# A change to a kernel

A Trainium2 kernel in raw Bass. Each change is traced through the code before it is run; then its result is given, and at the end why.

## The inputs

From the reference program:

~~~python
D_MODEL = 1024
BATCH = 1
SEQ = 256
DEPTH = 2
HEAD_DIM = 64
MEM_HEADS = 4
MEM_WIDTH = MEM_HEADS * HEAD_DIM
SB_HEADS = (D_MODEL - MEM_WIDTH) // (2 * HEAD_DIM)
MOBA_HEADS = SB_HEADS
SB_WIDTH = SB_HEADS * HEAD_DIM
MOBA_WIDTH = MOBA_HEADS * HEAD_DIM
MIX_WIDTH = SB_WIDTH + MOBA_WIDTH + MEM_WIDTH
IN_COLS = 4 * SB_WIDTH + 4 * MOBA_WIDTH + 2 * MEM_WIDTH
MEM_LEN = 256
SB_BLOCK = 128
MOBA_BLOCK = 256
MOBA_TOPK = 3
MOBA_Q_CHUNK = 64
ROPE_THETA = 500000.0
ROPE_DIMS = HEAD_DIM // 4
NORM_EPS = 1e-6
NEG_INF = -1e30
DEPTH_2 = 1
BLOCK = 128
N_META = 16
META_PAD = BLOCK - N_META
WINDOW = 128
ROPE_THETA_2 = 10000.0
RMS_EPS = 1e-6
NEG_INF_2 = -1e30
SWA_Q_HEADS = 16
SWA_KV_HEADS = 4
SWA_GROUP = SWA_Q_HEADS // SWA_KV_HEADS
SWA_WIDTH = SWA_Q_HEADS * HEAD_DIM
DIFF_HEADS = 8
DIFF_V_DIM = 2 * HEAD_DIM
DIFF_WIDTH = DIFF_HEADS * DIFF_V_DIM
D_FF = ((8 * D_MODEL // 3 + 255) // 256) * 256
QA_COLS = SWA_Q_HEADS * HEAD_DIM
KA_COLS = SWA_KV_HEADS * HEAD_DIM
def setup_inputs(seed=0):
    out = dict(first_inputs(seed))
    for name, value in second_inputs(seed + 1).items():
        if name != "x":
            out[name + "_2"] = value
    return out
def setup_inputs(seed=0):
    import zlib
    import numpy as np
    out = dict(_drawn_inputs(seed))
    spreads = {}
    factors = {'norm_g': 3.161,
     'mem_norm_g': 8.0,
     'attn_sink_2': 64.0,
     'diff_subln_gain_2': 3.383,
     'post_mix_gain_2': 3.394,
     'pre_ffn_gain_2': 3.45,
     'post_ffn_gain_2': 16.605}
    for name, (base, spread) in spreads.items():
        noise = np.random.default_rng([zlib.crc32(name.encode()), seed]).standard_normal(out[name].shape)
        drawn = base * np.exp(spread * noise) if base else spread * noise
        out[name] = __import__('jax').numpy.asarray(drawn.astype(out[name].dtype))
    for name, factor in factors.items():
        out[name] = (out[name] * factor).astype(out[name].dtype)
    return out
~~~

## The kernel

This version passes the check below. Parts that the changes do not touch are left out, as marked.

~~~python
import math
from contextlib import ExitStack
import numpy as np
import concourse.bass as bass
from concourse import mybir
F32 = mybir.dt.float32
F32R = mybir.dt.float32r
BF16 = mybir.dt.bfloat16
ACT = mybir.ActivationFunctionType
ALU = mybir.AluOpType
AX = mybir.AxisListType
P = 128
D = 1024
T = 256
NT = T // P
KC = D // P
DEPTH = 2
DH = 64
MEM_HEADS = 4
MEMW = MEM_HEADS * DH
SBW = (D - MEMW) // 2
ROPE1 = DH // 4
THETA1, THETA2 = 500000.0, 10000.0
EPS = 1e-6
NEG = -1e30
META = 16
KVH = 4
QA, KA, VA = 1024, 256, 256
QB = KB = VB = 1024
IN2 = QA + KA + VA + QB + KB + VB + 2 * D
DIFF_HEADS = 8
DFF = ((8 * D // 3 + 255) // 256) * 256
LAMBDA_INIT = 0.8 - 0.6 * math.exp(-0.3 * 0)
SCALE = DH ** -0.5
NSLOT = 5
NRAW = 4
UK = 2
NSTAGE = 3
NGAIN = 2
SMALL_BANK = 6
SMALL = 6
SPLIT_AHEAD = 3
SPLIT_LAST = ("diff", "mb", "wo", "bswa", "mkv")
C_ID, C_TRI, C_ONE = 0, 128, 256
C_COS1 = 384
C_SIN1 = C_COS1 + NT * ROPE1
C_COS2 = C_SIN1 + NT * ROPE1
C_SIN2 = C_COS2 + NT * DH
C_COSM = C_SIN2 + NT * DH
C_SINM = C_COSM + DH
C_END = C_SINM + DH
B_ID, B_SB, B_LOW, B_UP, B_END = 0, 128, 256, 384, 512
# ... lines 53 to 57 left out
    def angles(pos, theta, dims):
        inv = np.float32(theta) ** (-np.arange(dims // 2, dtype=np.float32) * np.float32(2.0)
                                    / np.float32(dims))
        a = pos.astype(np.float32)[:, None] * inv.astype(np.float32)[None, :]
        c, s = np.cos(a.astype(np.float64)), np.sin(a.astype(np.float64))
        return np.concatenate([c, c], 1), np.concatenate([-s, s], 1)
# ... lines 64 to 74 left out
KINDS = {
# ... lines 76 to 82 left out
    def __init__(self):
        self.groups, self.steps, self.units = [], [], []
        self.bank_user = {}
        self.count = dict.fromkeys(("attn", "evac_act", "evac_dve", "jobs", "softs", "sbs", "outs", "batches",
                                    "his", "gated", "roped", "pts", "blends", "norms", "rstd", "norm_done",
                                    "groups", "silus", "turns", "halves"), 0)
    def next(self, name, n=1):
        self.count[name] += n
        return self.count[name]
    def group(self, kind, banks, units, **kw):
        g = dict(kind=kind, banks=banks, t_done=[], free=[], **kw)
        if kind in KINDS:
            g["ga"] = self.next("attn") - 1
            g["by"] = "evac_act"
        elif kind == "mkv":
            g["by"] = "evac_act"
        else:
            g["by"] = None if kind in ("wo2", "fout") else "evac_dve"
        g["prev"] = [self.bank_user.get(b) for b in banks]
        for t, b in enumerate(banks):
            self.bank_user[b] = (g, t)
        g["units"] = [dict(loads=loads, operand=operand, chunks=chunks, g=g, first=(n == 0),
                           last=(n == len(units) - 1))
                      for n, (chunks, loads, operand) in enumerate(units)]
        self.groups.append(g)
        return g
SLOTS = {
# ... lines 110 to 125 left out
    for what, places in SLOTS[g["kind"]].items():
# ... lines 127 to 137 left out
def lay_out(timeline):
    due, steps = {}, []
    clock = 0.0
    order = []
    for what, arg in timeline:
        if what in ("unit", "unit_a") or (what == "unit_b" and arg["g"]["kind"] == "metakv"):
            order.append(arg)
    begun = ended = split = 0
    held = len(order)
    def splits(most=len(order)):
        nonlocal split
        while split < min(most, held) and split < begun + SPLIT_AHEAD and split < ended + NSLOT:
            steps.append(("split", order[split]))
            split += 1
    def part(name, u):
        nonlocal clock, begun, ended
        g = u["g"]
        tile = 0 if name == "unit" or g["kind"] == "metakv" else 1
        if tile == 0:
            assert order[begun] is u
            begun += 1
        steps.append((name, u))
        if name == "unit_end":
            assert order[ended] is u
            ended += 1
        if g["kind"] not in SPLIT_LAST:
            splits()
        if u["last"] and (g["by"] or g["kind"] == "gates"):
            steps.append(("evac", dict(g=g, t=tile)))
            if g["kind"] in ("mb", "swa", "diff") and tile == 1:
                steps.append(("rope", dict(g=g)))
        if u["last"] and g["kind"] in KINDS and name == "unit_end":
            for at, some in attention_slots(g).items():
                due.setdefault(clock + 0.5 + at, []).extend(some)
        clock += 0.5
        for k in sorted(k for k in due if k <= clock):
            steps.extend(due.pop(k))
        if g["kind"] in SPLIT_LAST:
            splits()
    for what, arg in timeline:
        if what == "splits":
            splits(arg)
        elif what == "hold":
            held = arg
        elif what == "unit":
            if arg["g"]["kind"] != "metakv":
                part("unit", arg)
# ... lines 185 to 197 left out
def number(pl, steps):
    slot_dmas = [0] * NRAW
    reader = {}
# ... lines 201 to 210 left out
    gate_before = {}
    def ring(s, free, of=""):
        n = len(ring_free)
        s[of + "bank"] = SMALL_BANK + n % 2
        s[of + "bank_free"] = ring_free[n - 2] if n >= 2 else None
        ring_free.append(free)
    for what, s in steps:
        g = s.get("g") if isinstance(s, dict) else None
        if what in ("unit", "unit_end"):
            tile = 0 if what == "unit" or g["kind"] == "metakv" else 1
            for c in range(*s["chunks"]):
                reader[(s["operand"] if s["operand"] != "f" else "m", c % KC, tile)] = s
            if what == "unit_end":
                s["ended"] = True
            if s["last"]:
                if tile or g["kind"] == "metakv":
                    g["t_done"].append(("unit_used", s["u"] + 1))
                else:
                    g["t_done"].append(("group_done", pl.next("groups")))
        elif what == "split":
            u = len(pl.units)
            s["u"], s["slot"], s["raw"] = u, u % NSLOT, u % NRAW
            slot_dmas[s["raw"]] += 16 * sum(1 if load[1] == 1 else UK for load in s["loads"])
            s["landed"] = slot_dmas[s["raw"]]
            s["width"] = sum(reps * width for _, reps, _, _, _, _, width in s["loads"])
# ... lines 236 to 305 left out
        elif what in ("norm", "addnorm", "metanorm"):
# ... lines 307 to 326 left out
        if what in ("turn_norm", "turn_meta", "turn_f", "turn_mix"):
# ... lines 328 to 345 left out
def make_plan(W):
    pl = Plan()
    line = []
    def cols(w, rows, *ranges):
        return (w, rows, ranges)
    def add(gi):
        line.extend(("unit", u) for u in gi["units"])
    def units_of(loads_of, operand):
        return [((c, c + UK), loads_of(c), operand) for c in range(0, KC, UK)]
    def norm(what="norm", **kw):
        N = dict(**kw)
        return [(what, dict(norm=N, t=t)) for t in range(1 if what == "metanorm" else NT)]
    def norm_turns(source, dest, t):
        return [("turn_norm", dict(source=source, dest=dest, t=t, c=c)) for c in range(0, KC, 4)]
    def half(N, g, t):
        return ("half", dict(norm=N[0][1]["norm"], g=g, t=t))
    w1 = [W["w_in"][layer] for layer in range(DEPTH)]
    pairs = 0
    def banks():
        nonlocal pairs
        pairs += 1
        return (0, 1) if pairs % 2 else (2, 3)
    def memory_norm():
        return (norm(source="mem", dest="mem_n"),
                [turn for t in range(NT) for turn in norm_turns("mem_n", "m", t)])
    def memory_keys(layer, extra):
        g = pl.group("mkv", banks(), units_of(
            lambda c: [(0, 1, W["w_mem_kv"][layer], c, 0, 0, 2 * MEMW)], "m"), layer=layer)
        side(g, extra)
        return ("turn_mk", dict(mkv=g))
    def side(gi, extra):
        for n, u in enumerate(gi["units"]):
            line.append(("unit", u))
            line.extend(extra.get(n, []))
    def head_group(layer, kind, p, where=None):
        base = {"sb": 0, "mb": 4 * SBW, "mem": 8 * SBW}[kind]
        if kind == "mem":
            def loads(c):
                return [(0, 1, w1[layer], c, base, 0, 512)]
            mix = [("mix", 6), ("mix", 7)]
        else:
            def loads(c):
                return [(0, 4, w1[layer], c, base + p * P, SBW, P)]
            mix = [("mix", {"sb": 0, "mb": 3}[kind] + p)]
        return pl.group(kind, where or banks(), units_of(loads, "h"), layer=layer, pair=p, mix=mix)
    def meta_group(n):
        c0 = ([QA] + [QA + KA + VA + QB + k * 512 for k in range(4)])[n]
        return pl.group("metakv", (2 + n % 2,), units_of(lambda c: [(0, 1, W["w_in_2"], c, c0, 0, 512)],
                                                         "ms"), n=n)
    def with_meta(gi, n, extra):
        for i, (u, m) in enumerate(zip(gi["units"], meta_group(n)["units"])):
            line.append(("unit", u))
            line.append(("unit", m))
            line.extend(extra.get(i, []))
    for layer in range(DEPTH):
        if layer == 0:
            first = norm(source="x", dest="xn")
            line.extend([first[0], ("splits", 1)])
            line.extend(norm_turns("xn", "h", 0))
            line.extend([first[1], ("hold", 2), ("splits", 2)])
            mem_norm, turns = memory_norm()
            units = head_group(layer, "sb", 0)["units"]
            line.append(("unit_a", units[0]))
            line.extend(norm_turns("xn", "h", 1) + [("hold", 10 ** 6)])
            line.append(("unit_a", units[1]))
            line.extend(("unit_b", u) for u in units[:2])
            line.extend(("unit", u) for u in units[2:])
# ... lines 413 to 430 left out
        outs = [pl.group("wo", banks() if layer == 0 else ((2, 3), (0, 1))[n], units_of(
            lambda c, n=n: [(0, 1, W["w_out"][layer], c, n * 512, 0, 512)], "mix"),
            layer=layer, n=n) for n in range(2)]
        a, b = (o["units"] for o in outs)
        for us in (a, b):
            us[2]["chunks"], us[3]["chunks"] = us[3]["chunks"], us[2]["chunks"]
            us[2]["loads"], us[3]["loads"] = us[3]["loads"], us[2]["loads"]
        line.extend(("unit", u) for u in a[:3] + b[:3])
# ... lines 439 to 442 left out
            line.append(after[0])
            line.extend(("unit_b", u) for u in (a[3], b[3]))
            turn_keys = memory_keys(layer + 1, {0: [after[1]], 2: norm_turns("xn", "h", 0), 3: norm_turns("xn", "h", 1)})
        else:
            final, after = norm(source="x", dest="x"), norm(source="x", dest="xn")
            line.append(final[0])
            line.extend(("unit_b", u) for u in (a[3], b[3]))
            side(meta_group(4), {0: [after[0], final[1]]})
            line.extend(norm_turns("xn", "h", 0))
            line.append(after[1])
    w2 = W["w_in_2"]
    for kv in range(KVH):
        def loads(c, kv=kv):
            return [(0, 1, w2, c, kv * 256, 0, 256), (256, 2, w2, c, QA + kv * DH, KA, DH)]
        g = pl.group("swa", (0, 1), units_of(loads, "h"), kv=kv, mix=[("mix", 2 * kv), ("mix", 2 * kv + 1)])
        if kv == 0:
            line.extend(("unit_a", u) for u in g["units"][:3])
            line.extend(norm_turns("xn", "h", 1))
            line.append(("unit_a", g["units"][3]))
            line.extend(("unit_b", u) for u in g["units"])
        else:
            add(g)
    for d in range(DIFF_HEADS):
        def loads(c, d=d):
            return [(0, 3, w2, c, QA + KA + VA + d * P, QB, P)]
        add(pl.group("diff", (0, 1), units_of(loads, "h"), d=d, mix=[("m", d)]))
# ... lines 469 to 471 left out
    for n in range(4):
        g = pl.group("gates", (0, 1), units_of(
            lambda c, n=n: [(0, 1, w2, c, IN2 - 2 * D + n * 512, 0, 512)], "h"), n=n)
        side(g, {2: [("flush", None), ("settle", None)]} if n == 0 else
             {1: [("gate_swa", dict(n=n - 1))]} if n < 3 else {3: [("tables", None)]})
    bd = [pl.group("bdiff", (2, 3) if n == 0 else (4, 5), units_of(
        lambda c, n=n: [(0, 1, W["w_branch_diff_2"], c, n * 512, 0, 512)], "m"), n=n)
# ... lines 479 to 481 left out
    wo2 = [pl.group("wo2", (n, 2 + n), units_of(
        lambda c, n=n: [(0, 1, W["w_out_2"], c, n * 512, 0, 512)], "mix"), n=n) for n in range(2)]
    a, b = (g["units"] for g in wo2)
    line.extend(("unit", u) for u in a[:2])
    for t in range(NT):
        line.append(norm_turns("xn", "mix", t)[1])
    line.extend(("unit", u) for u in b[:2])
    post, pre = norm("addnorm"), norm(source="x", dest="xn")
    for t, name in enumerate(("unit_a", "unit_b")):
        for g, units in zip(wo2, (a, b)):
            line.extend((name, u) for u in units[2:])
            line.append(half(post, g, t))
        if t == 0:
            line.extend([post[0], pre[0]])
    line.extend(norm_turns("xn", "h", 0) + [post[1]])
    nf = DFF // 256
    fin = []
    for j in range(nf):
        def loads(c, j=j):
            return [(0, 2, W["w_ffn_in_2"], c, j * 256, DFF, 256)]
        fin.append((j, units_of(loads, "h")))
    fo = [pl.group("fout", (n, 2 + n), [], n=n) for n in range(2)]
    def outs_of(j):
        return [dict(loads=[(0, 1, W["w_ffn_out_2"], 2 * j, n * 512, 0, 512)],
                     operand="f", chunks=(2 * j, 2 * j + UK), g=fo[n],
                     first=(j == 0), last=(j == nf - 1)) for n in range(2)]
    for j, us in fin:
        g = pl.group("ffn", (4, 5), us, j=j)
        if j == 0:
            line.extend(("unit_a", u) for u in g["units"][:2])
            line.append(pre[1])
            line.extend(("unit_a", u) for u in g["units"][2:])
            line.extend(norm_turns("xn", "h", 1))
            line.extend(("unit_b", u) for u in g["units"])
        else:
            line.extend(("unit", u) for u in g["units"][:2])
            line.append(("turn_f", dict(j=j - 1, f=last_g)))
            line.extend(("unit", u) for u in g["units"][2:])
            if j < nf - 1:
                line.extend(("unit", u) for u in outs_of(j - 1))
        last_g = g
    line.append(("tables", None))
    held = outs_of(nf - 2)
    line.extend(("unit_a", u) for u in held)
    line.append(("turn_f", dict(j=nf - 1, f=last_g)))
    last_outs = outs_of(nf - 1)
# ... lines 528 to 534 left out
    pl.steps = lay_out(line)
    number(pl, pl.steps)
    return pl
def build(nc, A, out):
    W = dict(w_in=[A["w_in"][i] for i in range(DEPTH)], w_mem_kv=[A["w_mem_kv"][i] for i in range(DEPTH)],
             w_out=[A["w_out"][i] for i in range(DEPTH)])
    for name in ("w_in_2", "w_branch_swa_2", "w_branch_diff_2", "w_out_2", "w_ffn_in_2", "w_ffn_out_2"):
        W[name] = A[name][0]
    pl = make_plan(W)
    U, STEPS = pl.units, pl.steps
    cf_dram = nc.inline_tensor(constant_tables(), name="const_f32").ap()
    ctx = ExitStack()
    with ctx:
        def sb(name, shape, dt=F32):
            return ctx.enter_context(nc.sbuf_tensor(name, shape, dt))
        def sem(name):
            return ctx.enter_context(nc.semaphore(name))
        psum = ctx.enter_context(nc.psum_tensor("psum", [P, 8, 512], F32))
        cf = sb("cf", [P, C_END])
        cb = sb("cb", [P, B_END], BF16)
        raw = sb("raw", [P, NRAW, UK, 512])
        w_hi = sb("w_hi", [P, NSLOT, UK, 512], F32R)
        w_lo = sb("w_lo", [P, NSLOT, UK, 512], F32R)
        x = sb("x", [P, NT, D])
        xn = sb("xn", [P, NT, D])
        gates = sb("gates", [P, NT, 2 * D])
        S_hi = {"h": sb("h_hi", [P, KC, T], F32R), "m": sb("m_hi", [P, KC, T], F32R),
                "mix": sb("mix_hi", [P, KC, T], F32R)}
        S_lo = {"h": sb("h_lo", [P, KC, T], F32R), "m": sb("m_lo", [P, KC, T], F32R),
                "mix": sb("mix_lo", [P, KC, T], F32R)}
        S_hi["f"], S_lo["f"] = S_hi["m"], S_lo["m"]
        gain = sb("gain", [P, NGAIN, D])
        stage = sb("stage", [P, NSTAGE, NT, 512])
        mkv = sb("mkv", [P, NT, 2 * MEMW])
        km_t = sb("km_t", [P, 2, T])
        sgate = sb("sgate", [P, 2, NT, 256])
        gtmp = sb("gtmp", [P, NT, 256])
        qk = sb("qk", [P, 2, 784])
        probs = sb("probs", [P, 4, NT, 272])
        p_t = sb("p_t", [P, 2, 512])
        p_tm = sb("p_tm", [P, 2, NT * P])
        meta_s = sb("meta_s", [P, KC, 3 * META], F32R)
        o_st = sb("o_st", [P, 2, NT, 256])
        sbt = sb("sbt", [P, 2, 384])
        rtmp = sb("rtmp", [P, 2, 5 * DH])
        stats = sb("stats", [P, 4, 8])
        rec = sb("rec", [P, 4, 4])
        nstat = sb("nstat", [P, 32])
# ... lines 583 to 586 left out
        sil = gtmp
        eps_col = sb("eps_col", [P, 1])
        hsum = sb("hsum", [P, 4])
        hstat = sb("hstat", [P, 32])
        gflat = gates[:].rearrange("p t d -> p (t d)")
        mem_v = gflat[:, 0:NT * D].rearrange("p (t d) -> p t d", t=NT)
        mem_n = gflat[:, NT * D:2 * NT * D].rearrange("p (t d) -> p t d", t=NT)
        meta_v = gflat[0:META, 0:D]
# ... lines 595 to 598 left out
        SRC = {"x": x, "xn": xn, "mem": mem_v, "mem_n": mem_n}
# ... lines 600 to 610 left out
        unit_used = sem("unit_used")
# ... lines 612 to 616 left out
        roped = sem("roped")
# ... lines 618 to 628 left out
        out_done = sem("out_done")
        out_used = sem("out_used")
# ... lines 631 to 647 left out
        pool_order = sem("pool_order")
        s_out = sem("s_out")
        SEM = dict(s_x0=s_x[0], s_x1=s_x[1], s_small=s_small, s_meta=s_meta,
# ... lines 651 to 654 left out
        def wait(eng, what):
            if what is not None:
                eng.wait_ge(SEM[what[0]], what[1])
        def rows(w, c):
            return w[c * P:(c + UK) * P, :].rearrange("(k p) n -> p k n", p=P)
# ... lines 660 to 667 left out
        for i, (what, s) in enumerate(STEPS):
# ... lines 669 to 698 left out
        def load_gain(eng, n):
            src, slot = gain_loads[n]
            if n >= NGAIN:
                eng.wait_ge(*gain_freed[n - NGAIN])
            eng.dma_start(gain[:, slot, :], src.partition_broadcast(P).rearrange("p a n -> p (a n)"))\
               .then_inc(s_gain[slot] if n else s_gain_first, 16)
        def bank_free(eng, g, t):
            prev = g["prev"][t]
            if prev is not None and prev[0]["by"]:
                eng.wait_ge(SEM[prev[0]["by"]], prev[0]["free"][prev[1]])
# ... lines 709 to 725 left out
        ffn = [g for g in pl.groups if g["kind"] == "ffn"]
# ... lines 727 to 756 left out
        def _(pool):
            order = [0]
            def link(ins):
                order[0] += 1
                ins.then_inc(pool_order, 1)
                pool.wait_ge(pool_order, order[0])
# ... lines 763 to 789 left out
            for i, (what, s) in enumerate(STEPS):
# ... lines 791 to 859 left out
                if g["kind"] == "swa":
                    link(last)
                    last = nc.gpsimd.tensor_copy(st[:, :, 320:384], st[:, :, 256:320])
                last.then_inc(roped, 1)
                pool.wait_ge(roped, g["roped"])
        @block.tensor
        def _(pe):
            def spin(times, n):
                for _ in range(times):
                    nc.tensor.matmul(psum[:, 5, 0:n], p_t[:, 0, 0:P], p_t[:, 0, 0:n], start=True, stop=True,
                                     skip_group_check=True)
# ... lines 871 to 873 left out
            def turn(pairs):
                for o, i, n in pairs:
                    last = nc.tensor.transpose(o, i, cf[0:n, C_ID:C_ID + n])
                last.then_inc(tp_done, 1)
            where = {}
            for i, (what, s) in enumerate(STEPS):
                if what in ("unit", "unit_end"):
# ... lines 881 to 886 left out
                    if u["first"]:
                        bank_free(pe, g, t)
                    bank = g["banks"][t]
                    if g["kind"] == "metakv":
                        if u["first"]:
                            pe.wait_ge(meta_padded, 2)
                        for kk in range(UK):
                            c = u["chunks"][0] + kk
                            for z, wx in enumerate((w_hi, w_lo)):
                                last = nc.tensor.matmul(
                                    psum[0:3 * META, bank, 0:n], meta_s[:, c, :], wx[:, u["slot"], kk, 0:n],
                                    start=u["first"] and kk == 0 and z == 0,
                                    stop=u["last"] and kk == UK - 1 and z == 1, skip_group_check=True)
                        last.then_inc(unit_used, 1)
                        continue
                    for kk in range(UK):
                        c = (u["chunks"][0] + kk) % KC
                        for z, (sx, wx) in enumerate(((S_hi, w_hi), (S_lo, w_hi), (S_hi, w_lo))):
                            last = nc.tensor.matmul(
                                psum[:, bank, 0:n], sx[name][:, c, t * P:(t + 1) * P], wx[:, u["slot"], kk, 0:n],
                                start=u["first"] and kk == 0 and z == 0, stop=u["last"] and kk == UK - 1 and z == 2,
                                skip_group_check=True)
                    if what == "unit_end":
                        last.then_inc(unit_used, 1)
                    elif u["last"]:
                        last.then_inc(group_done, 1)
# ... lines 913 to 930 left out
                elif what == "turn_f":
                    b = s["batch"]
                    wait(pe, s["bank_free"])
                    pe.wait_ge(evac_dve, s["f"]["free"][-1])
                    bank = s["bank"]
                    turn([(psum[:, bank, (c * NT + t) * P:(c * NT + t + 1) * P],
# ... lines 937 to 941 left out
                elif what == "turn_qk":
                    g = s["g"]
                    K = KINDS[g["kind"]]
# ... lines 945 to 968 left out
                elif what == "scores" and "mate" in s:
# ... lines 970 to 982 left out
                    def mm(o, l, r, start, stop=True):
                        return nc.tensor.matmul(o, l, r, start=start, stop=stop, skip_group_check=True)
                    idb = cb[:, B_ID:B_ID + P]
                    def query(h):
                        lo = 64 * (h["a"] % 2)
                        qoff = (h["a"] // 2) * T if kind in ("swa", "mem") else 0
                        return qk[lo:lo + 64, g["ga"] % 2, qoff:qoff + T]
                    def key(h):
                        lo = 64 * (h["a"] % 2)
                        if kind == "mem":
                            return km_t[lo:lo + 64, h["a"] // 2, :]
                        return qk[lo:lo + 64, g["ga"] % 2, koff:koff + (T + META if kind in ("swa", "diff") else T)]
                    if kind == "sb":
# ... lines 996 to 999 left out
                        for h in pair:
                            S = psum[:, 4 + h["j"] % 2]
                            mm(S[:, 0:P], idb, cb[:, B_SB:B_SB + P], False, False)
                            mm(S[:, T:T + P], idb, cb[:, B_SB:B_SB + P], False, True).then_inc(scores_done, 1)
                    elif kind == "mb":
# ... lines 1005 to 1008 left out
                        for h in pair:
                            S = psum[:, 4 + h["j"] % 2]
# ... lines 1011 to 1033 left out
                elif what == "later":
                    j = s["j"]
                    pe.wait_ge(sb_soft, s["sb"] + 1)
                    S = psum[:, 4 + j % 2]
# ... lines 1038 to 1058 left out
                elif what == "out":
# ... lines 1060 to 1081 left out
                    for t in range(NT):
# ... lines 1083 to 1087 left out
                        if kind in ("swa", "diff"):
                            last = nc.tensor.matmul(dst, p_tm[:, s["pt"] % 2, t * P:(t + 1) * P], vm,
                                                    start=False, stop=True)
                    last.then_inc(out_done, 1)
                elif what == "turn_mix":
                    g = s["g"]
                    b = s["batch"]
                    wait(pe, s["bank_free"])
                    pe.wait_ge(out_used, g["last_out"])
                    turn([(psum[:, s["bank"], (c * NT + t) * P:(c * NT + t + 1) * P],
                              o_st[:, g["ga"] % 2, t, c * P:(c + 1) * P], P)
# ... lines 1099 to 1104 left out
                elif what == "settle":
                    pe.wait_ge(probs_ready, pl.count["jobs"])
        @block.scalar
        def _(act):
            order = [0]
            def link(ins):
                order[0] += 1
                ins.then_inc(act_order, 1)
                act.wait_ge(act_order, order[0])
            def split(u):
                act.wait_ge(w_landed[u["raw"]], u["landed"])
                if u["u"] >= NSLOT:
                    act.wait_ge(unit_used, u["u"] - NSLOT + 1)
                n = u["width"]
                nc.scalar.activation(w_hi[:, u["slot"], :, 0:n], raw[:, u["raw"], :, 0:n], ACT.Copy)\
                    .then_inc(hi_ready, 1)
            nc.scalar.preload_act_table_set("natural_log_exp_and_others")
            act.wait_ge(eps_set, 1)
            for i, (what, s) in enumerate(STEPS):
                if what == "split":
                    split(s)
                elif what == "half":
                    g, t = s["g"], s["t"]
                    wait(act, s["ready"])
                    nc.scalar.activation(p_t[:, g["n"], :], psum[:, g["banks"][t], :], ACT.Square, scale=D ** -0.5,
                                         accum_out=hsum[:, 2 * t + g["n"]:2 * t + g["n"] + 1]).then_inc(half_summed, 1)
                elif what == "addnorm":
                    N, t = s["norm"], s["t"]
                    c = 4 * (N["n"] % 4) + 2 * t
                    ss, more, rs = hsum[:, 2 * t:2 * t + 1], hsum[:, 2 * t + 1:2 * t + 2], nstat[:, 16 + c:17 + c]
                    act.wait_ge(half_summed, s["half"])
                    link(nc.scalar.activation(more, more, ACT.Identity, bias=eps_col[:, :]))
                    link(nc.scalar.activation(ss, ss, ACT.Ln, bias=more))
                    nc.scalar.activation(rs, ss, ACT.Exp, scale=-0.5).then_inc(rstd_ready, 1)
                elif what in ("norm", "metanorm"):
                    N, t = s["norm"], s["t"]
                    wait(act, s["ready"])
                    if what == "norm":
                        srct = SRC[N["source"]][:, t, :]
# ... lines 1144 to 1153 left out
                elif what in ("turn_norm", "turn_meta", "turn_f", "turn_mix"):
                    b = s["batch"]
                    act.wait_ge(tp_done, b + 1)
                    wait(act, s["dest_free"])
                    dst, src = turn_aps(what, s)
                    nc.scalar.activation(dst[0], src, ACT.Copy).then_inc(turned_hi, 1)
                elif what == "evac":
# ... lines 1161 to 1165 left out
                    if kind in KINDS:
                        K = KINDS[kind]
# ... lines 1168 to 1207 left out
                elif what == "scores":
# ... lines 1209 to 1211 left out
                    if kind == "sb":
                        S = psum[:, 4 + j % 2, 0:384]
# ... lines 1214 to 1238 left out
                elif what == "turn_p":
                    kind = s["g"]["kind"]
                    act.wait_ge(tp_done, s["batch"] + 1)
                    if s["pt"] >= 2:
                        act.wait_ge(out_done, s["pt_free"])
                    n = 384 if kind == "mb" else 512
                    last = nc.scalar.activation(p_t[:, s["pt"] % 2, 0:n], psum[:, s["bank"], 0:n], ACT.Copy)
# ... lines 1246 to 1250 left out
                elif what == "out" and s["g"]["kind"] == "diff":
                    act.wait_ge(out_done, s["o"] + 1)
                    d = s["g"]["d"]
                    c = 4 * (d % 4)
# ... lines 1255 to 1263 left out
        def _(dve):
            order = [0]
            def link(ins):
                order[0] += 1
                ins.then_inc(dve_order, 1)
                dve.wait_ge(dve_order, order[0])
            def split(u):
                dve.wait_ge(w_landed[u["raw"]], u["landed"])
                dve.wait_ge(hi_ready, u["u"] + 1)
                if u["u"] >= NSLOT:
                    dve.wait_ge(unit_used, u["u"] - NSLOT + 1)
                n = u["width"]
                nc.vector.tensor_tensor(w_lo[:, u["slot"], :, 0:n], raw[:, u["raw"], :, 0:n],
                                        w_hi[:, u["slot"], :, 0:n].bitcast(F32), ALU.subtract)\
                    .then_inc(lo_ready, 1)
            nc.vector.memset(eps_col[:], EPS).then_inc(eps_set, 1)
            nc.vector.memset(p_t[:, 0, :], 0.0).then_inc(warm_zero, 1)
            for i, (what, s) in enumerate(STEPS):
# ... lines 1282 to 1295 left out
                elif what == "half":
                    g, t = s["g"], s["t"]
                    dve.wait_ge(*gain_use[i][1:])
                    dve.wait_ge(half_summed, s["half"])
                    at = slice(g["n"] * 512, (g["n"] + 1) * 512)
                    link(nc.vector.tensor_tensor(xn[:, t, at], psum[:, g["banks"][t], :],
# ... lines 1302 to 1345 left out
                    nc.vector.tensor_copy(km_t[:].rearrange("p c k -> p (c k)"), psum[:, s["bank"], :])\
# ... lines 1347 to 1492 left out
_INS = ["x", "mem", "norm_g", "w_in", "mem_norm_g", "w_mem_kv", "w_out", "final_norm_g", "meta_tokens_2",
# ... lines 1494 to 1496 left out
def kernel(**inputs):
# ... lines 1498 to 1503 left out
    for name in _INS:
        a = _np.ascontiguousarray(inputs[name])
        arrays[f"in_{name}"] = a
        args[name] = nc.dram_tensor(f"in_{name}", a.shape, _mybir.dt.from_np(a.dtype), kind="ExternalInput").ap()
    out = nc.dram_tensor("out", (1, T, D), F32, kind="ExternalOutput").ap()
# ... lines 1509 to 1512 left out
~~~

## The check

Each version is built for the chip and then run in the instruction-level simulator with its race detector on. The run must end, and the outputs must be finite and agree with the reference within bounds. A version can fail by a data race, a semaphore race, a deadlock, NaN or inf, wrong values, a read of memory that it has not written, or a refusal by the build. The simulator fills memory that was never written with NaN and refuses most reads of bytes that still belong to an earlier tile. The race detector takes semaphore waits and drains, with what follows from them, as order. Queue order serves between TensorE's matmuls and transposes, except in the row-tile case below; on another engine it does not order a compute instruction's write after an earlier compute instruction's read, whatever the distance. It also counts as data races, when nothing orders them, two engines on one PSUM bank and 32-partition quadrant, reads included; two matmuls from different row tiles of one tiling mode into one bank and quadrant; and two Pool instructions in which different Q7 cores both read or both write the same 16 partitions, the cores being counted from each operand's start partition. A wait on an engine's compute instruction covers its earlier compute instructions. Most reads of SBUF or PSUM bytes last written under another tensor's name are refused, padding included.

## Change 1, to the kernel above

~~~diff
--- before.py
+++ after.py
@@ -1,4 +1,5 @@
 import math
+from collections import deque
 from contextlib import ExitStack
 import numpy as np
 import concourse.bass as bass
@@ -33,6 +34,8 @@
 LAMBDA_INIT = 0.8 - 0.6 * math.exp(-0.3 * 0)
 SCALE = DH ** -0.5
 NSLOT = 5
+M_SLOTS = (5, 6)
+LATE_SLOTS = (7, 8, 9, 10, 11)
 NRAW = 4
 UK = 2
 NSTAGE = 3
@@ -40,6 +43,7 @@
 SMALL_BANK = 6
 SMALL = 6
 SPLIT_AHEAD = 3
+FAR_AHEAD = 6
 SPLIT_LAST = ("diff", "mb", "wo", "bswa", "mkv")
 C_ID, C_TRI, C_ONE = 0, 128, 256
 C_COS1 = 384
@@ -139,14 +143,27 @@
     due, steps = {}, []
     clock = 0.0
     order = []
+    ahead = SPLIT_AHEAD
+    free, user = deque(range(NSLOT)), {}
     for what, arg in timeline:
-        if what in ("unit", "unit_a") or (what == "unit_b" and arg["g"]["kind"] == "metakv"):
+        if what == "more_slots":
+            for slot in arg:
+                free.appendleft(slot)
+                user[slot] = len(order) - 1
+        elif what == "fewer_slots":
+            for slot in arg:
+                free.remove(slot)
+        elif what in ("unit", "unit_a"):
+            slot = free.popleft()
+            arg["slot"], arg["before"] = slot, user.get(slot, -1)
+            user[slot] = len(order)
+            free.append(slot)
             order.append(arg)
     begun = ended = split = 0
     held = len(order)
     def splits(most=len(order)):
         nonlocal split
-        while split < min(most, held) and split < begun + SPLIT_AHEAD and split < ended + NSLOT:
+        while split < min(most, held) and split < begun + ahead and order[split]["before"] < ended:
             steps.append(("split", order[split]))
             split += 1
     def part(name, u):
@@ -178,7 +195,11 @@
         if what == "splits":
             splits(arg)
         elif what == "hold":
-            held = arg
+            held = len(order) if arg is None else order.index(arg)
+        elif what == "ahead":
+            ahead = arg
+        elif what in ("more_slots", "fewer_slots"):
+            continue
         elif what == "unit":
             if arg["g"]["kind"] != "metakv":
                 part("unit", arg)
@@ -222,6 +243,11 @@
                 reader[(s["operand"] if s["operand"] != "f" else "m", c % KC, tile)] = s
             if what == "unit_end":
                 s["ended"] = True
+                if s["slot"] in M_SLOTS:
+                    c0 = 4 * M_SLOTS.index(s["slot"])
+                    for c in range(c0, c0 + 4):
+                        for t in range(NT):
+                            reader[("m", c, t)] = s
             if s["last"]:
                 if tile or g["kind"] == "metakv":
                     g["t_done"].append(("unit_used", s["u"] + 1))
@@ -229,7 +255,7 @@
                     g["t_done"].append(("group_done", pl.next("groups")))
         elif what == "split":
             u = len(pl.units)
-            s["u"], s["slot"], s["raw"] = u, u % NSLOT, u % NRAW
+            s["u"], s["raw"] = u, u % NRAW
             slot_dmas[s["raw"]] += 16 * sum(1 if load[1] == 1 else UK for load in s["loads"])
             s["landed"] = slot_dmas[s["raw"]]
             s["width"] = sum(reps * width for _, reps, _, _, _, _, width in s["loads"])
@@ -402,11 +428,11 @@
             first = norm(source="x", dest="xn")
             line.extend([first[0], ("splits", 1)])
             line.extend(norm_turns("xn", "h", 0))
-            line.extend([first[1], ("hold", 2), ("splits", 2)])
             mem_norm, turns = memory_norm()
             units = head_group(layer, "sb", 0)["units"]
+            line.extend([first[1], ("hold", units[2]), ("splits", 2)])
             line.append(("unit_a", units[0]))
-            line.extend(norm_turns("xn", "h", 1) + [("hold", 10 ** 6)])
+            line.extend(norm_turns("xn", "h", 1) + [("hold", None)])
             line.append(("unit_a", units[1]))
             line.extend(("unit_b", u) for u in units[:2])
             line.extend(("unit", u) for u in units[2:])
@@ -432,6 +458,8 @@
             lambda c, n=n: [(0, 1, W["w_out"][layer], c, n * 512, 0, 512)], "mix"),
             layer=layer, n=n) for n in range(2)]
         a, b = (o["units"] for o in outs)
+        if layer == DEPTH - 1:
+            line.append(("ahead", FAR_AHEAD))
         for us in (a, b):
             us[2]["chunks"], us[3]["chunks"] = us[3]["chunks"], us[2]["chunks"]
             us[2]["loads"], us[3]["loads"] = us[3]["loads"], us[2]["loads"]
@@ -443,19 +471,23 @@
             line.append(after[0])
             line.extend(("unit_b", u) for u in (a[3], b[3]))
             turn_keys = memory_keys(layer + 1, {0: [after[1]], 2: norm_turns("xn", "h", 0), 3: norm_turns("xn", "h", 1)})
+            line.append(("more_slots", M_SLOTS))
         else:
             final, after = norm(source="x", dest="x"), norm(source="x", dest="xn")
             line.append(final[0])
             line.extend(("unit_b", u) for u in (a[3], b[3]))
             side(meta_group(4), {0: [after[0], final[1]]})
             line.extend(norm_turns("xn", "h", 0))
-            line.append(after[1])
+            line.extend([("hold", None), ("ahead", SPLIT_AHEAD), after[1]])
     w2 = W["w_in_2"]
     for kv in range(KVH):
         def loads(c, kv=kv):
             return [(0, 1, w2, c, kv * 256, 0, 256), (256, 2, w2, c, QA + kv * DH, KA, DH)]
         g = pl.group("swa", (0, 1), units_of(loads, "h"), kv=kv, mix=[("mix", 2 * kv), ("mix", 2 * kv + 1)])
+        if kv == KVH - 1:
+            line.append(("fewer_slots", M_SLOTS))
         if kv == 0:
+            line.insert(line.index(after[0]), ("hold", g["units"][1]))
             line.extend(("unit_a", u) for u in g["units"][:3])
             line.extend(norm_turns("xn", "h", 1))
             line.append(("unit_a", g["units"][3]))
@@ -472,6 +504,8 @@
     for n in range(4):
         g = pl.group("gates", (0, 1), units_of(
             lambda c, n=n: [(0, 1, w2, c, IN2 - 2 * D + n * 512, 0, 512)], "h"), n=n)
+        if n == 2:
+            line.extend([("more_slots", LATE_SLOTS), ("ahead", FAR_AHEAD)])
         side(g, {2: [("flush", None), ("settle", None)]} if n == 0 else
              {1: [("gate_swa", dict(n=n - 1))]} if n < 3 else {3: [("tables", None)]})
     bd = [pl.group("bdiff", (2, 3) if n == 0 else (4, 5), units_of(
@@ -482,46 +516,49 @@
     wo2 = [pl.group("wo2", (n, 2 + n), units_of(
         lambda c, n=n: [(0, 1, W["w_out_2"], c, n * 512, 0, 512)], "mix"), n=n) for n in range(2)]
     a, b = (g["units"] for g in wo2)
-    line.extend(("unit", u) for u in a[:2])
+    post, pre = norm("addnorm"), norm(source="x", dest="xn")
+    turns = [norm_turns("xn", "h", t) for t in range(NT)]
+    line.extend(("unit_a", u) for u in a[:2])
     for t in range(NT):
         line.append(norm_turns("xn", "mix", t)[1])
-    line.extend(("unit", u) for u in b[:2])
-    post, pre = norm("addnorm"), norm(source="x", dest="xn")
-    for t, name in enumerate(("unit_a", "unit_b")):
-        for g, units in zip(wo2, (a, b)):
-            line.extend((name, u) for u in units[2:])
-            line.append(half(post, g, t))
-        if t == 0:
-            line.extend([post[0], pre[0]])
-    line.extend(norm_turns("xn", "h", 0) + [post[1]])
+    line.extend(("unit_a", u) for u in b[:2] + a[2:])
+    line.append(half(post, wo2[0], 0))
+    line.extend(("unit_a", u) for u in b[2:])
+    line.extend([half(post, wo2[1], 0), post[0], pre[0]])
+    line.extend(("unit_b", u) for u in a[:2] + b[:2] + a[2:])
+    line.append(half(post, wo2[0], 1))
+    line.append(("unit_b", b[2]))
+    line.extend(turns[0])
+    line.append(("unit_b", b[3]))
+    line.extend([half(post, wo2[1], 1), post[1], pre[1]])
     nf = DFF // 256
-    fin = []
-    for j in range(nf):
-        def loads(c, j=j):
-            return [(0, 2, W["w_ffn_in_2"], c, j * 256, DFF, 256)]
-        fin.append((j, units_of(loads, "h")))
+    def hidden(j, banks):
+        return pl.group("ffn", banks, units_of(
+            lambda c: [(0, 2, W["w_ffn_in_2"], c, j * 256, DFF, 256)], "h"), j=j)
+    f0, f1 = hidden(0, (4, 5)), hidden(1, (0, 1))
     fo = [pl.group("fout", (n, 2 + n), [], n=n) for n in range(2)]
     def outs_of(j):
         return [dict(loads=[(0, 1, W["w_ffn_out_2"], 2 * j, n * 512, 0, 512)],
                      operand="f", chunks=(2 * j, 2 * j + UK), g=fo[n],
                      first=(j == 0), last=(j == nf - 1)) for n in range(2)]
-    for j, us in fin:
-        g = pl.group("ffn", (4, 5), us, j=j)
-        if j == 0:
-            line.extend(("unit_a", u) for u in g["units"][:2])
-            line.append(pre[1])
-            line.extend(("unit_a", u) for u in g["units"][2:])
-            line.extend(norm_turns("xn", "h", 1))
-            line.extend(("unit_b", u) for u in g["units"])
-        else:
-            line.extend(("unit", u) for u in g["units"][:2])
-            line.append(("turn_f", dict(j=j - 1, f=last_g)))
-            line.extend(("unit", u) for u in g["units"][2:])
-            if j < nf - 1:
-                line.extend(("unit", u) for u in outs_of(j - 1))
+    line.extend(("unit_a", u) for u in f0["units"] + f1["units"][:3])
+    line.extend(turns[1])
+    line.append(("unit_a", f1["units"][3]))
+    line.extend(("unit_b", u) for u in f0["units"] + f1["units"][:2])
+    line.append(("turn_f", dict(j=0, f=f0)))
+    line.extend(("unit_b", u) for u in f1["units"][2:])
+    last_g = f1
+    for j in range(2, nf):
+        g = hidden(j, (4, 5))
+        line.extend(("unit", u) for u in g["units"][:2])
+        line.append(("turn_f", dict(j=j - 1, f=last_g)))
+        line.extend(("unit", u) for u in g["units"][2:])
+        if j < nf - 2:
+            for i in (0, 1) if j == 2 else (j - 1,):
+                line.extend(("unit", u) for u in outs_of(i))
         last_g = g
     line.append(("tables", None))
-    held = outs_of(nf - 2)
+    held = outs_of(nf - 3) + outs_of(nf - 2)
     line.extend(("unit_a", u) for u in held)
     line.append(("turn_f", dict(j=nf - 1, f=last_g)))
     last_outs = outs_of(nf - 1)
@@ -553,8 +590,8 @@
         cf = sb("cf", [P, C_END])
         cb = sb("cb", [P, B_END], BF16)
         raw = sb("raw", [P, NRAW, UK, 512])
-        w_hi = sb("w_hi", [P, NSLOT, UK, 512], F32R)
-        w_lo = sb("w_lo", [P, NSLOT, UK, 512], F32R)
+        w_hi0 = sb("w_hi", [P, NSLOT, UK, 512], F32R)
+        w_lo0 = sb("w_lo", [P, NSLOT, UK, 512], F32R)
         x = sb("x", [P, NT, D])
         xn = sb("xn", [P, NT, D])
         gates = sb("gates", [P, NT, 2 * D])
@@ -564,19 +601,11 @@
                 "mix": sb("mix_lo", [P, KC, T], F32R)}
         S_hi["f"], S_lo["f"] = S_hi["m"], S_lo["m"]
         gain = sb("gain", [P, NGAIN, D])
-        stage = sb("stage", [P, NSTAGE, NT, 512])
-        mkv = sb("mkv", [P, NT, 2 * MEMW])
-        km_t = sb("km_t", [P, 2, T])
-        sgate = sb("sgate", [P, 2, NT, 256])
         gtmp = sb("gtmp", [P, NT, 256])
-        qk = sb("qk", [P, 2, 784])
-        probs = sb("probs", [P, 4, NT, 272])
         p_t = sb("p_t", [P, 2, 512])
         p_tm = sb("p_tm", [P, 2, NT * P])
         meta_s = sb("meta_s", [P, KC, 3 * META], F32R)
         o_st = sb("o_st", [P, 2, NT, 256])
-        sbt = sb("sbt", [P, 2, 384])
-        rtmp = sb("rtmp", [P, 2, 5 * DH])
         stats = sb("stats", [P, 4, 8])
         rec = sb("rec", [P, 4, 4])
         nstat = sb("nstat", [P, 32])
@@ -587,6 +616,28 @@
         sil = gtmp
         eps_col = sb("eps_col", [P, 1])
         hsum = sb("hsum", [P, 4])
+        with ExitStack() as attention:
+            def early(name, shape):
+                return attention.enter_context(nc.sbuf_tensor(name, shape, F32))
+            stage = early("stage", [P, NSTAGE, NT, 512])
+            mkv = early("mkv", [P, NT, 2 * MEMW])
+            km_t = early("km_t", [P, 2, T])
+            sgate = early("sgate", [P, 2, NT, 256])
+            qk = early("qk", [P, 2, 784])
+            probs = early("probs", [P, 4, NT, 272])
+            sbt = early("sbt", [P, 2, 384])
+            rtmp = early("rtmp", [P, 2, 5 * DH])
+        w_hi2 = sb("w_hi2", [P, len(LATE_SLOTS), UK, 512], F32R)
+        w_lo2 = sb("w_lo2", [P, len(LATE_SLOTS), UK, 512], F32R)
+        def weights(u):
+            if u["slot"] in LATE_SLOTS:
+                n = u["slot"] - LATE_SLOTS[0]
+                return w_hi2[:, n], w_lo2[:, n]
+            if u["slot"] in M_SLOTS:
+                c = 4 * M_SLOTS.index(u["slot"])
+                return [S[:, c:c + 4, :].rearrange("p c t -> p (c t)").rearrange("p (k n) -> p k n", k=UK)
+                        for S in (S_hi["m"], S_lo["m"])]
+            return w_hi0[:, u["slot"]], w_lo0[:, u["slot"]]
         hstat = sb("hstat", [P, 32])
         gflat = gates[:].rearrange("p t d -> p (t d)")
         mem_v = gflat[:, 0:NT * D].rearrange("p (t d) -> p t d", t=NT)
@@ -887,6 +938,7 @@
                     if u["first"]:
                         bank_free(pe, g, t)
                     bank = g["banks"][t]
+                    w_hi, w_lo = weights(u)
                     if g["kind"] == "metakv":
                         if u["first"]:
                             pe.wait_ge(meta_padded, 2)
@@ -894,7 +946,7 @@
                             c = u["chunks"][0] + kk
                             for z, wx in enumerate((w_hi, w_lo)):
                                 last = nc.tensor.matmul(
-                                    psum[0:3 * META, bank, 0:n], meta_s[:, c, :], wx[:, u["slot"], kk, 0:n],
+                                    psum[0:3 * META, bank, 0:n], meta_s[:, c, :], wx[:, kk, 0:n],
                                     start=u["first"] and kk == 0 and z == 0,
                                     stop=u["last"] and kk == UK - 1 and z == 1, skip_group_check=True)
                         last.then_inc(unit_used, 1)
@@ -903,7 +955,7 @@
                         c = (u["chunks"][0] + kk) % KC
                         for z, (sx, wx) in enumerate(((S_hi, w_hi), (S_lo, w_hi), (S_hi, w_lo))):
                             last = nc.tensor.matmul(
-                                psum[:, bank, 0:n], sx[name][:, c, t * P:(t + 1) * P], wx[:, u["slot"], kk, 0:n],
+                                psum[:, bank, 0:n], sx[name][:, c, t * P:(t + 1) * P], wx[:, kk, 0:n],
                                 start=u["first"] and kk == 0 and z == 0, stop=u["last"] and kk == UK - 1 and z == 2,
                                 skip_group_check=True)
                     if what == "unit_end":
@@ -1113,10 +1165,14 @@
                 act.wait_ge(act_order, order[0])
             def split(u):
                 act.wait_ge(w_landed[u["raw"]], u["landed"])
-                if u["u"] >= NSLOT:
-                    act.wait_ge(unit_used, u["u"] - NSLOT + 1)
+                if u["before"] >= 0:
+                    act.wait_ge(unit_used, u["before"] + 1)
+                if u["slot"] in LATE_SLOTS:
+                    act.wait_ge(out_done, pl.count["outs"])
+                    act.wait_ge(out_used, pl.count["outs"])
+                    act.wait_ge(roped, pl.count["roped"])
                 n = u["width"]
-                nc.scalar.activation(w_hi[:, u["slot"], :, 0:n], raw[:, u["raw"], :, 0:n], ACT.Copy)\
+                nc.scalar.activation(weights(u)[0][:, :, 0:n], raw[:, u["raw"], :, 0:n], ACT.Copy)\
                     .then_inc(hi_ready, 1)
             nc.scalar.preload_act_table_set("natural_log_exp_and_others")
             act.wait_ge(eps_set, 1)
@@ -1270,11 +1326,12 @@
             def split(u):
                 dve.wait_ge(w_landed[u["raw"]], u["landed"])
                 dve.wait_ge(hi_ready, u["u"] + 1)
-                if u["u"] >= NSLOT:
-                    dve.wait_ge(unit_used, u["u"] - NSLOT + 1)
+                if u["before"] >= 0:
+                    dve.wait_ge(unit_used, u["before"] + 1)
                 n = u["width"]
-                nc.vector.tensor_tensor(w_lo[:, u["slot"], :, 0:n], raw[:, u["raw"], :, 0:n],
-                                        w_hi[:, u["slot"], :, 0:n].bitcast(F32), ALU.subtract)\
+                hi, lo = weights(u)
+                nc.vector.tensor_tensor(lo[:, :, 0:n], raw[:, u["raw"], :, 0:n], hi[:, :, 0:n].bitcast(F32),
+                                        ALU.subtract)\
                     .then_inc(lo_ready, 1)
             nc.vector.memset(eps_col[:], EPS).then_inc(eps_set, 1)
             nc.vector.memset(p_t[:, 0, :], 0.0).then_inc(warm_zero, 1)
~~~

### Trace

1. Hunks in order.
- `deque` import; new constants `M_SLOTS`, `LATE_SLOTS`, `FAR_AHEAD`.
- `lay_out`: slots come from a FIFO `free`, each unit stores `slot` and `before`; new `ahead`, `more_slots`, `fewer_slots`; `hold` now takes a unit or None.
- `number`: units in M slots become readers of "m"; `u % NSLOT` goes.
- `make_plan`: holds by unit, M slots lent from the layer-1 memory keys until swa kv=3, late slots from gates n=2, wo2/ffn reordered, `f1` on banks (0, 1), outputs delayed.
- `build`: attention buffers in a closed stack, `w_hi2`/`w_lo2` over them, `weights(u)`.
- PE operands use `weights(u)`; ACT split waits on `before`, plus `out_done`, `out_used`, `roped` for late slots; DVE split waits on `before`.

2. Slot numbering. `u = len(pl.units)` at the split equals the index in `order`, since splits walk `order`. `assert order[ended] is u` keeps `unit_used` in that order. Thus `unit_used >= before + 1` means the former user has ended. First five units have `before` = -1 and need no wait; unit 5 takes slot 0 with `before` 0 and waits for 1, as the old `u - NSLOT + 1` did.

3. Can a unit be met before its split? The late slots go in front of five old ones, giving ten in FIFO order. Let a[0] of wo2 be unit k; a[:2], b[:2], a[2:], b[2:] are k..k+7, begun before any ends. k+7 needs k-3, already ended. f0 is k+8..k+11, needing up to k+1; f1[3] is k+15, needing k+5. All wo2 units ended before f0 begins. The limit never starves a unit. Ends follow k..k+7, then f0, f1, so the asserts hold.

4. The removed `unit_b` clause for metakv: printed metakv units enter as "unit" by `side` or `with_meta`, so they still enter `order`. Part of the layer loop is left out, so an unseen use stays open.

5. `line.insert(line.index(after[0]), ("hold", g["units"][1]))`. `index` compares by value. `after[0]` is `("norm", {norm: {source: "x", dest: "xn"}, t: 0})`, and `first[0]`, the first element of `line`, has the same value. The hold therefore lands at index 0. What does this do? `held` becomes a large index; `("splits", 1)` still limits to one; then `("hold", units[2])` and `("hold", None)` replace it. The hold before this `after[0]` is simply absent, so splits there run up to 6 ahead. They still need `order[split]["before"] < ended`, so every wait names a unit that ended earlier in the steps. This changes timing, not order of data.

6. `order.index(arg)` for the swa unit: its `loads` has two entries and all earlier ones have one, so list comparison is False at once. For sb units[2] the chunk integer differs. No recursion into `g`.

7. M slots. Each takes four chunks of "m": 4*256 = 1024 = 2*512 words, contiguous, under the same tensor name. `more_slots` follows the last mkv unit, the last reader of "m", so `before` is that unit. `fewer_slots` stands before swa kv=3; slots 5 and 6 are in `free` and no kv=3 unit gets them. Diff groups later write "m"; `reader[("m", c, t)] = s` gives these writes the M unit as predecessor, replacing any earlier reader. The use of `reader` is in left-out lines of `number`.

8. Space. Late tensors: 2*5*4096 = 40960 bytes. Freed: stage 12288, mkv 4096, km_t 2048, sgate 4096, qk 6272, probs 8704, sbt 3072, rtmp 2560, together 43136. The late tensors fit where those stood, with 2176 left for `hstat` at 128. The total does not grow.

9. Ordering over the aliased bytes. V, probs and mkv reads by PE end before all of `out_done`; sgate reads belong to outputs, covered by `out_used`; Pool's stage and rtmp accesses end by `roped`. ACT waits for all three totals. DVE writes `w_lo2` only after `hi_ready >= u + 1`, which follows those ACT waits. Matmuls read only `0:n`, the width both engines wrote under the new names.

10. Can ACT wait for outputs that come later in its own queue? Late `before` is the last unit of gates 1, so no late split is emitted until it ended. The `flush` and `settle` in gates 0 stand earlier; attention work is due by then. Diff "out" steps of ACT are ahead of the split. No cycle shows.

11. Bank reuse by f1. `bank_free` skips wo2, whose `by` is None. Who orders f1's matmul in bank 0 after the readers of wo2[0] tile 0, and bank 1 after wo2[1] tile 0? Both are read by `half(..., 0)`, on ACT and DVE. f1 reads "h" from `turns[0]`, which needs pre[0], which needs post[0], which needs both halves. PE has waited for those copies. Bank 1 is also a tile-0 bank of wo2, so it closes on the same chain.

12. fout is created after f1: banks 0 and 1 wait for f1's `evac_dve` values; banks 2 and 3 were read by half 1, which precedes the "h" tile 1 feeding fout tile 1. f2 on (4, 5) has f0 as predecessor.

13. The "m" ring for the hidden values: DFF = 2816, nf = 11, four groups fit. Trip j=2 turns f1 then runs outputs 0 and 1; middle trip j=5 turns 4 over group 0, finished at j=2; j=8 runs output 7; j=10 turns 9 over group 5. Then outputs 8 and 9 are held, turn 10 overwrites group 6, which is finished. No live group is overwritten.

14. Evacuation of f1 tile 0 is now emitted before `turn_f` of j=0. Is the product buffer double, and does its free wait name j-2 rather than j-1? A wait on turn 0 would be circular, since that turn waits for `s["f"]["free"][-1]`, the later f0 tile 1. Those DVE and `turn_f` source lines are left out. `o_st` has two halves, but its use here is unseen, so no fault follows. `sil = gtmp` is indexed by tile at most; its waits are also unseen.

15. Turns between b[2] and b[3]: pre[0] precedes them, and "h" tile 0's last readers, the gates, ended. half 1 writes xn tile 1, not tile 0. The `half` order 0, then 1 per tile keeps the `addnorm` sums complete. New matmul, copy and subtract operands keep dtype F32R in SBUF and the same two-block shape, so they are legal as before.

16. Weighing. The misplaced hold is real but affects only pace. The riskiest new access is the write of `w_hi2`/`w_lo2` over attention buffers, closed by `act.wait_ge(out_done, pl.count["outs"])` with its two neighbours and the DVE's `hi_ready` wait. The remaining doubt is the unseen ffn evacuation around f0 and f1, where a deadlock or overwrite would arise. The printed lines give no failure, so a pass is forecast.

Verdict before the run: it passes the check (chance of passing: 71 in 100).

### Result

The version failed with a data race.

~~~text
RaceCondition: Single-core race (core 0)
WRITE(hstat) without proper synchronization with prior op READ(rtmp) which is Pool instruction #163, but this WRITE is only synchronized with Pool instructions through #155.
Prior Instruction I-994 :  PL TensorTensor wait:S[pool_order]>=52 out=[dt.float32@stage_set+2560:[[3072, 128], [1, 256]]] in=[dt.float32@rtmp_set:[[640, 128], [1, 256]], dt.float32@rtmp_set+320:[[640, 128], [1, 256]]] op=AluOpType.add  update:S[roped]++1
Current Instruction I-8416 : ACT Activation wait:S[out_done]>=49 out=[dt.float32@gtmp_set:[[512, 128], [1, 128]], dt.float32@hstat_set:[[32, 128], [1, 1]]] in=[dt.float32@psum_set+3584:[[4096, 128], [1, 128]], 0, 1, 0] func=ActivationFunctionType.Square 
~~~

## Trying a fix

The message sets an ACT `Square`, whose second output is `hstat`, against Pool's add reading `rtmp`, elements 0 to 255 and 320 to 575. ACT is synchronized through Pool #155; the reader is #163. The change closes the `attention` stack before `hstat = sb("hstat", [P, 32])`, so `hstat` takes freed space. Freed buffers before `rtmp` total 40576 bytes; `w_hi2` and `w_lo2` take 40960. Thus `hstat` begins 384 bytes into `rtmp`, at element 96, inside the first operand. Step 8 counts that space but not lifetime: diff outputs use `hstat` while Pool still ropes. `out_done` at 49 does not cover that add. `hstat` needs bytes of its own through attention, and an allocation that precedes the stack gives it those. Waiting for Pool would leave later rope writes free to overwrite statistics. No other printed allocation follows the closed stack except the guarded late weights.

~~~diff
--- before.py
+++ after.py
@@ -617,4 +617,5 @@
         eps_col = sb("eps_col", [P, 1])
         hsum = sb("hsum", [P, 4])
+        hstat = sb("hstat", [P, 32])
         with ExitStack() as attention:
             def early(name, shape):
@@ -639,5 +640,4 @@
                         for S in (S_hi["m"], S_lo["m"])]
             return w_hi0[:, u["slot"]], w_lo0[:, u["slot"]]
-        hstat = sb("hstat", [P, 32])
         gflat = gates[:].rearrange("p t d -> p (t d)")
         mem_v = gflat[:, 0:NT * D].rearrange("p (t d) -> p t d", t=NT)
~~~

With `hstat` allocated before the stack opens, only `w_hi2` and `w_lo2` reuse the attention bytes, and their first writes wait for `out_done`, `out_used` and `roped`. The peak rises by 128 bytes to the original sum, and the late 40960 bytes still fit in 43136. The race was met during diff attention, so later faults may be hidden: the late-slot writes and the left-out ffn evacuation around f0 and f1. Steps 9 and 11 support the former, so a pass is likelier. Chance of passing: 81 in 100.

The patched version passed the check.

The pass confirms that the shared bytes were the fault and that no second fault hid behind it in the simulator; the patched version was not run on a chip. The patch cures it, adds no wait and gives up no part of the change. "Steps 9 and 11 support the former" is wrong for 11, which concerns f1's PSUM banks. That "only `w_hi2` and `w_lo2` reuse" the bytes holds for printed allocations. The lines that write `hstat` and read `rtmp` are left out; the message shows both accesses.

## Why change 1 failed

The check's rule decides: a write by ACT to bytes that Pool reads needs the order of semaphore waits or drains. Before the change `hstat` was allocated while every attention buffer was still open, so it had bytes of its own and needed no order against Pool. The Trainium skill's architecture overview states that engines run in parallel and that unsynchronised access to the same memory is a real hazard, so a chip could corrupt rope data or the statistics (not run).

The trace in hindsight. Step 8 held the answer: it put `hstat` in the 2176 bytes left after the late weights, and then used the figure only for space. Its sums are right, and setting them against the list of freed buffers would have named the one beneath. Step 9 nevertheless checked only `w_hi2` and `w_lo2` as new tenants of the freed bytes. Step 1 also listed only those two.

Step 9, headed as ordering over the aliased bytes, checked the three waits for late splits and never asked who writes `hstat`. In the diff `hstat` is an unchanged context line that now stands after the closed stack. Step 10 even noted that the diff "out" steps come before the late splits, hence before their waits.

Step 16 consequently named the wrong access as the riskiest, and its claim that the printed lines give no failure was false as far as the overlap goes. Step 5's misplaced hold also stands in the patched version, which passes. Step 6 is wrong that all earlier units have one load: the first unit of the same swa group has two, but its chunk number differs, so `order.index(arg)` still finds the right unit.

To carry over. When a change closes an allocation scope early so that its bytes can be reused, place every buffer allocated after the close, unchanged small ones included, and check the first use of each against the last accesses to the old buffers beneath it.
